# Resizing the shared SBUF slot pool that holds weight units and activations

A Trainium2 kernel in Tile, reviewed for correctness before it was run.

## The reference

~~~python
import math
import jax, jax.numpy as jnp
from jax import lax
import numpy as np
D_MODEL = 1024
BATCH = 1
SEQ = 512
DEPTH = 2
HEAD_DIM = 64
BLOCK = 128
A_HEADS = 8
A_PATTERNS = ((128, 1), (512, 4), (2048, 16))
A_WIDTH = A_HEADS * HEAD_DIM
B_HEADS = 4
B_QK_DIM = HEAD_DIM
B_V_DIM = 2 * HEAD_DIM
B_WIDTH = B_HEADS * B_V_DIM
C_HEADS = 8
C_Q_RANK = 768
C_KV_RANK = 256
C_NOPE = 64
C_ROPE = 32
C_V = 64
C_WIDTH = C_HEADS * C_V
ROPE_THETA = 10000.0
REL_BUCKETS = 32
REL_MAX_DIST = 2048
IN_SIZES = (A_WIDTH, A_WIDTH, A_WIDTH,
            2 * B_HEADS * B_QK_DIM, 2 * B_HEADS * B_QK_DIM, B_WIDTH,
            C_Q_RANK, C_KV_RANK, C_ROPE)
D_IN = 3 * A_WIDTH + 4 * B_HEADS * B_QK_DIM + B_WIDTH + C_Q_RANK + C_KV_RANK + C_ROPE
N_BRANCH = 3
FFN_HIDDEN = -(-8 * D_MODEL // (3 * 256)) * 256
EPS = 1e-6
NEG = -1e30
kernel_name = 'hybrid_gated_dilated_diff_mla_block'
def rmsnorm(x, g):
    xf = x.astype(jnp.float32)
    y = xf * lax.rsqrt(jnp.mean(xf * xf, axis=-1, keepdims=True) + EPS)
    return (y * g.astype(jnp.float32)).astype(x.dtype)
def t5_bucket(dist):
    dist = jnp.maximum(dist, 0)
    exact = REL_BUCKETS // 2
    log_ratio = jnp.log(jnp.maximum(dist, 1).astype(jnp.float32) / exact) / math.log(REL_MAX_DIST / exact)
    large = jnp.minimum(exact + (log_ratio * (REL_BUCKETS - exact)).astype(jnp.int32), REL_BUCKETS - 1)
    return jnp.where(dist < exact, dist, large)
def rope(x, cos, sin):
    half = x.shape[-1] // 2
    xf = x.astype(jnp.float32)
    x1, x2 = xf[..., :half], xf[..., half:]
    return jnp.concatenate([x1 * cos - x2 * sin, x2 * cos + x1 * sin], axis=-1).astype(x.dtype)
def to_query_blocks(t):
    b, s = t.shape[:2]
    return t.reshape(b, s // BLOCK, BLOCK, *t.shape[2:]).swapaxes(0, 1)
def from_query_blocks(o):
    nq, b = o.shape[:2]
    return o.swapaxes(0, 1).reshape(b, nq * BLOCK, *o.shape[3:])
def dilated_window_attention(q, k, v, bias_table):
    b, s, h, hd = q.shape
    scale = hd ** -0.5
    outs, lses = [], []
    for window, dil in A_PATTERNS:
        n_back = window // dil
        sub_len = s // dil
        nb = -(-sub_len // BLOCK)
        lp = nb * BLOCK
        def to_sub(t):
            t = t.reshape(b, sub_len, dil, h, hd).transpose(0, 2, 1, 3, 4)
            t = jnp.pad(t, ((0, 0), (0, 0), (0, lp - sub_len), (0, 0), (0, 0)))
            return t.reshape(b, dil, nb, BLOCK, h, hd)
        def window_keys(t):
            prev = jnp.pad(t, ((0, 0), (0, 0), (1, 0), (0, 0), (0, 0), (0, 0)))[:, :, :-1]
            return jnp.concatenate([prev, t], axis=3)
        qb = to_sub(q)
        kw = window_keys(to_sub(k))
        vw = window_keys(to_sub(v))
        qi = jnp.arange(BLOCK)[:, None]
        kj = jnp.arange(2 * BLOCK)[None, :]
        step = qi + BLOCK - kj
        in_band = (step >= 0) & (step <= n_back)
        blk = jnp.arange(nb)[:, None, None]
        valid = in_band[None] & ((blk > 0) | (kj[None] >= BLOCK))
        bias = bias_table[t5_bucket(step * dil)].transpose(2, 0, 1)
        sc = jnp.einsum('brnqhc,brnkhc->brnhqk', qb, kw).astype(jnp.float32) * scale + bias
        sc = jnp.where(valid[:, None], sc, NEG)
        lse = jax.nn.logsumexp(sc, axis=-1)
        p = jnp.exp(sc - lse[..., None])
        o = jnp.einsum('brnhqk,brnkhc->brnqhc', p.astype(v.dtype), vw)
        o = o.reshape(b, dil, lp, h, hd)[:, :, :sub_len].transpose(0, 2, 1, 3, 4).reshape(b, s, h, hd)
        lse = lse.transpose(0, 1, 2, 4, 3).reshape(b, dil, lp, h)[:, :, :sub_len]
        lse = lse.transpose(0, 2, 1, 3).reshape(b, s, h)
        outs.append(o)
        lses.append(lse)
    w = jax.nn.softmax(jnp.stack(lses, axis=0), axis=0)
    out = jnp.einsum('gbsh,gbshc->bshc', w, jnp.stack(outs, axis=0).astype(jnp.float32))
    return out.astype(q.dtype).reshape(b, s, h * hd)
def differential_attention(q1, q2, k1, k2, v, lam, bias_table):
    s = q1.shape[1]
    scale = q1.shape[-1] ** -0.5
    kpos = jnp.arange(s)
    def block(args):
        i, qa, qb = args
        qpos = i * BLOCK + jnp.arange(BLOCK)
        dist = qpos[:, None] - kpos[None, :]
        causal = dist >= 0
        bias = bias_table[t5_bucket(dist)].transpose(2, 0, 1)
        def probs(qx, kx):
            sc = jnp.einsum('bqhc,bkhc->bhqk', qx, kx).astype(jnp.float32) * scale + bias
            return jax.nn.softmax(jnp.where(causal, sc, NEG), axis=-1)
        p = probs(qa, k1) - lam * probs(qb, k2)
        return jnp.einsum('bhqk,bkhc->bqhc', p.astype(v.dtype), v)
    o = lax.map(block, (jnp.arange(s // BLOCK), to_query_blocks(q1), to_query_blocks(q2)))
    return from_query_blocks(o)
def mla_attention(q_nope, q_rope, k_nope, k_rope, v):
    s = q_nope.shape[1]
    scale = (C_NOPE + C_ROPE) ** -0.5
    kpos = jnp.arange(s)
    def block(args):
        i, qn, qr = args
        qpos = i * BLOCK + jnp.arange(BLOCK)
        causal = qpos[:, None] >= kpos[None, :]
        sc = (jnp.einsum('bqhc,bkhc->bhqk', qn, k_nope)
              + jnp.einsum('bqhr,bkr->bhqk', qr, k_rope)).astype(jnp.float32) * scale
        p = jax.nn.softmax(jnp.where(causal, sc, NEG), axis=-1)
        return jnp.einsum('bhqk,bkhc->bqhc', p.astype(v.dtype), v)
    o = lax.map(block, (jnp.arange(s // BLOCK), to_query_blocks(q_nope), to_query_blocks(q_rope)))
    return from_query_blocks(o)
def setup_inputs(seed: int = 0) -> dict:
    key = jax.random.key(seed)
    ks = jax.random.split(key, 24)
    f32 = jnp.float32
    def nrm(k, shape, scale):
        return jax.random.normal(k, shape, f32) * scale
    def gain(k, shape):
        return 1.0 + 0.05 * jax.random.normal(k, shape, f32)
    return {
        'x': nrm(ks[0], (BATCH, SEQ, D_MODEL), 1.0),
        'rel_bias_table': nrm(ks[1], (REL_BUCKETS, A_HEADS + B_HEADS), 0.5),
        'ln_mix_g': gain(ks[2], (DEPTH, D_MODEL)),
        'w_in': nrm(ks[3], (DEPTH, D_MODEL, D_IN), D_MODEL ** -0.5),
        'lambda_q1': nrm(ks[4], (DEPTH, B_QK_DIM), 0.1),
        'lambda_k1': nrm(ks[5], (DEPTH, B_QK_DIM), 0.1),
        'lambda_q2': nrm(ks[6], (DEPTH, B_QK_DIM), 0.1),
        'lambda_k2': nrm(ks[7], (DEPTH, B_QK_DIM), 0.1),
        'diff_subln_g': gain(ks[8], (DEPTH, B_V_DIM)),
        'mla_q_norm_g': gain(ks[9], (DEPTH, C_Q_RANK)),
        'w_uq': nrm(ks[10], (DEPTH, C_Q_RANK, C_HEADS * (C_NOPE + C_ROPE)), C_Q_RANK ** -0.5),
        'mla_kv_norm_g': gain(ks[11], (DEPTH, C_KV_RANK)),
        'w_ukv': nrm(ks[12], (DEPTH, C_KV_RANK, C_HEADS * (C_NOPE + C_V)), C_KV_RANK ** -0.5),
        'w_gate': nrm(ks[13], (DEPTH, D_MODEL, N_BRANCH * D_MODEL), D_MODEL ** -0.5),
        'b_gate': nrm(ks[14], (DEPTH, N_BRANCH * D_MODEL), 0.1),
        'w_br_a': nrm(ks[15], (DEPTH, A_WIDTH, D_MODEL), A_WIDTH ** -0.5),
        'w_br_b': nrm(ks[16], (DEPTH, B_WIDTH, D_MODEL), B_WIDTH ** -0.5),
        'w_br_c': nrm(ks[17], (DEPTH, C_WIDTH, D_MODEL), C_WIDTH ** -0.5),
        'w_o': nrm(ks[18], (DEPTH, D_MODEL, D_MODEL), D_MODEL ** -0.5),
        'ln_ffn_g': gain(ks[19], (DEPTH, D_MODEL)),
        'w_ffn_gate': nrm(ks[20], (DEPTH, D_MODEL, FFN_HIDDEN), D_MODEL ** -0.5),
        'w_ffn_up': nrm(ks[21], (DEPTH, D_MODEL, FFN_HIDDEN), D_MODEL ** -0.5),
        'w_ffn_down': nrm(ks[22], (DEPTH, FFN_HIDDEN, D_MODEL), FFN_HIDDEN ** -0.5),
        'final_norm_g': gain(ks[23], (D_MODEL,)),
    }
def reference(x, rel_bias_table, ln_mix_g, w_in, lambda_q1, lambda_k1, lambda_q2, lambda_k2,
              diff_subln_g, mla_q_norm_g, w_uq, mla_kv_norm_g, w_ukv, w_gate, b_gate,
              w_br_a, w_br_b, w_br_c, w_o, ln_ffn_g, w_ffn_gate, w_ffn_up, w_ffn_down,
              final_norm_g):
    b, s, _ = x.shape
    f32 = jnp.float32
    split_points = [int(c) for c in np.cumsum(IN_SIZES)[:-1]]
    pos = jnp.arange(s, dtype=f32)
    inv_freq = ROPE_THETA ** (-jnp.arange(0, C_ROPE, 2, dtype=f32) / C_ROPE)
    ang = pos[:, None] * inv_freq[None, :]
    cos, sin = jnp.cos(ang), jnp.sin(ang)
    bias_a = rel_bias_table[:, :A_HEADS]
    bias_b = rel_bias_table[:, A_HEADS:]
    for l in range(DEPTH):
        h = rmsnorm(x, ln_mix_g[l])
        proj = h @ w_in[l]
        qa, ka, va, qb, kb, vb, cq, ckv, kr = jnp.split(proj, split_points, axis=-1)
        ya = dilated_window_attention(qa.reshape(b, s, A_HEADS, HEAD_DIM),
                                      ka.reshape(b, s, A_HEADS, HEAD_DIM),
                                      va.reshape(b, s, A_HEADS, HEAD_DIM), bias_a)
        lam_init = 0.8 - 0.6 * math.exp(-0.3 * l)
        lam = (jnp.exp(jnp.sum(lambda_q1[l].astype(f32) * lambda_k1[l].astype(f32)))
               - jnp.exp(jnp.sum(lambda_q2[l].astype(f32) * lambda_k2[l].astype(f32))) + lam_init)
        q_pair = qb.reshape(b, s, B_HEADS, 2, B_QK_DIM)
        k_pair = kb.reshape(b, s, B_HEADS, 2, B_QK_DIM)
        ob = differential_attention(q_pair[..., 0, :], q_pair[..., 1, :],
                                    k_pair[..., 0, :], k_pair[..., 1, :],
                                    vb.reshape(b, s, B_HEADS, B_V_DIM), lam, bias_b)
        yb = (rmsnorm(ob, diff_subln_g[l]) * (1.0 - lam_init)).reshape(b, s, B_WIDTH)
        qc = (rmsnorm(cq, mla_q_norm_g[l]) @ w_uq[l]).reshape(b, s, C_HEADS, C_NOPE + C_ROPE)
        q_nope = qc[..., :C_NOPE]
        q_rope = rope(qc[..., C_NOPE:], cos[:, None, :], sin[:, None, :])
        kvc = (rmsnorm(ckv, mla_kv_norm_g[l]) @ w_ukv[l]).reshape(b, s, C_HEADS, C_NOPE + C_V)
        k_nope, vc = kvc[..., :C_NOPE], kvc[..., C_NOPE:]
        k_rope = rope(kr, cos, sin)
        yc = mla_attention(q_nope, q_rope, k_nope, k_rope, vc).reshape(b, s, C_WIDTH)
        gates = jax.nn.sigmoid((h @ w_gate[l] + b_gate[l]).astype(f32)).astype(x.dtype)
        gates = gates.reshape(b, s, N_BRANCH, D_MODEL)
        merged = (gates[:, :, 0] * (ya @ w_br_a[l]) + gates[:, :, 1] * (yb @ w_br_b[l])
                  + gates[:, :, 2] * (yc @ w_br_c[l]))
        x = x + merged @ w_o[l]
        h = rmsnorm(x, ln_ffn_g[l])
        x = x + (jax.nn.silu(h @ w_ffn_gate[l]) * (h @ w_ffn_up[l])) @ w_ffn_down[l]
    return rmsnorm(x, final_norm_g)
_drawn_inputs = setup_inputs
def setup_inputs(seed=0):
    import zlib
    import numpy as np
    out = dict(_drawn_inputs(seed))
    spreads = {}
    factors = {'mla_q_norm_g': 8.0, 'mla_kv_norm_g': 5.442}
    for name, (base, spread) in spreads.items():
        noise = np.random.default_rng([zlib.crc32(name.encode()), seed]).standard_normal(out[name].shape)
        drawn = base * np.exp(spread * noise) if base else spread * noise
        out[name] = __import__('jax').numpy.asarray(drawn.astype(out[name].dtype))
    for name, factor in factors.items():
        out[name] = (out[name] * factor).astype(out[name].dtype)
    return out
~~~

## The kernel before

This version passed the check below.

Parts that the change does not touch are left out, as marked.

~~~python
import math
from collections import deque
import numpy as np
import concourse.bass as bass
import concourse.tile as tile
from concourse import mybir
F32 = mybir.dt.float32
F32R = mybir.dt.float32r
AF = mybir.ActivationFunctionType
ALU = mybir.AluOpType
PSUM = bass.MemoryType.PSUM
DRAM = bass.MemoryType.DRAM
D = 1024
S = 512
P = 128
NT = 4
KD = 8
DEPTH = 2
FF = 2816
NF = 22
HD = 64
AH, BH, CH = 8, 4, 8
CQ, CKV, CR = 768, 256, 32
EPS = 1e-6
BIG = 1e30
NSLOT = 68
DEPTH_OF_THREADS = 3
CROWD = 4.0
EARLY = -0.2
LATE = 0.3
NEAR = (8, 4, 2)
FAR = (12, 9, 8)
OFF_QA, OFF_KA, OFF_VA = 0, 512, 1024
OFF_QB, OFF_KB, OFF_VB = 1536, 2048, 2560
OFF_CQ, OFF_CKV = 3072, 3840
NORM_ROWS = {"ln_mix_g": DEPTH, "ln_ffn_g": DEPTH}
WEIGHTS = ["w_in", "w_uq", "w_ukv", "w_gate", "w_br_a", "w_br_b", "w_br_c", "w_o",
           "w_ffn_gate", "w_ffn_up", "w_ffn_down"]
def shape_constants():
    d = np.arange(S)
    lr = np.log(np.maximum(d, 1).astype(np.float32) / np.float32(16)) / np.float32(math.log(2048 / 16))
    bucket = np.where(d < 16, d, np.minimum(16 + (lr * np.float32(16)).astype(np.int32), 31))
    j = np.arange(640)
    dist = 511 - j
    dc = np.clip(dist, 0, 511)
    onehot = np.zeros((32, 640), np.float32)
    onehot[bucket[dc], j] = 1.0
    mult = ((dist >= 0) & (dist <= 128)).astype(np.int64) + (dist % 4 == 0) + (dist % 16 == 0)
    lnm = np.where((dist >= 0) & (mult > 0), np.log(np.maximum(mult, 1)), -BIG).astype(np.float32)
    caus = np.where(dist >= 0, 0.0, -BIG).astype(np.float32)
    ustat = np.concatenate([np.tile(lnm, (AH, 1)), np.tile(caus, (BH, 1))], 0).astype(np.float32)
    inv = np.float32(10000.0) ** (-np.arange(0, CR, 2, dtype=np.float32) / np.float32(CR))
    ang = np.arange(S, dtype=np.float32)[:, None] * inv[None, :]
    cos = np.cos(ang).reshape(NT, P, 16).transpose(1, 0, 2)
    sin = np.sin(ang).reshape(NT, P, 16).transpose(1, 0, 2)
    rope = np.concatenate([cos, cos, -sin, sin], axis=2).astype(np.float32)
    pk = 384 + np.arange(P)[:, None] - np.arange(S)[None, :]
    cstrip = np.where(pk >= 0, 0.0, -BIG).astype(np.float32)
    return {
        "c_onehot": onehot,
        "c_ustat": ustat,
        "c_rope": np.ascontiguousarray(rope.reshape(P, NT * 64)),
        "c_strip": cstrip,
        "c_ident": np.eye(P, dtype=np.float32),
    }
def rng(a, n):
    return np.arange(a, a + n)
class Job:
    def __init__(self, units, body, ready=None):
        self.units, self.body, self.ready = units, body, ready
        self.base = None
class Clock:
    HOP = 0.18
    def __init__(self):
        self.free = {e: 0.0 for e in ("tensor", "vector", "scalar", "gpsimd", "sync", "dma")}
        self.written, self.read = {}, {}
    def cost(self, eng, op, out, rest):
        n = out.free_size()
        psum = any(a.space == PSUM for a in [out] + rest)
        if eng == "tensor":
            return max(0.107, n / 2400)
        if eng == "scalar":
            return ((172 if psum else 224) + n) / 1400
        if eng == "vector":
            fast = op in ("tensor_scalar", "tensor_copy") and not psum
            return ((120 if psum else 58) + n * (4 if op == "reciprocal" else 0.5 if fast else 1)) / 960
        return 0.15 + n * (0.0023 if op == "tensor_tensor" else 0.001)
    def note(self, eng, op, out, rest, extra):
        free = self.free
        if op == "dma_start":
            at = max(free[eng], *(self.read.get(out.name, (0.0,))[:1]))
            free[eng] = at + (1.0 if eng == "gpsimd" else 0.45)
            free["dma"] = max(free["dma"], free[eng]) + out.nbytes() / 360e3
            self.written[out.name] = (free["dma"] + 1.5, "dma")
            return
        at = free[eng]
        for a in rest:
            t, e = self.written.get(a.name, (0.0, eng))
            at = max(at, t + (self.HOP if e != eng else 0.0))
        for a in [out] + extra:
            for seen in (self.written, self.read):
                t, e = seen.get(a.name, (0.0, eng))
                at = max(at, t + (self.HOP if e != eng else 0.0))
        end = at + self.cost(eng, op, out, rest)
        free[eng] = end
        for a in rest:
            if self.read.get(a.name, (0.0, eng))[0] <= end:
                self.read[a.name] = (end, eng)
        for a in [out] + extra:
            self.written[a.name] = (end, eng)
    def last(self, tile):
        return max(self.written.get(tile.name, (0.0,))[0], self.read.get(tile.name, (0.0,))[0])
    def ready(self, tiles):
        return max([self.written.get(t.name, (0.0,))[0] for t in tiles], default=0.0)
class Engine:
    def __init__(self, clock, name, eng):
        self.clock, self.name, self.eng = clock, name, eng
    def __getattr__(self, op):
        f = getattr(self.eng, op)
        def call(*args, **kw):
            aps = [a for a in list(args) + list(kw.values()) if isinstance(a, bass.AP)]
            extra = []
            if op == "tensor_tensor_reduce":
                extra = [aps.pop()]
            if "accum_out" in kw:
                extra = [kw["accum_out"]]
                aps = [a for a in aps if a is not kw["accum_out"]]
            self.clock.note(self.name, op, aps[0], aps[1:], extra)
            return f(*args, **kw)
        return call
class Core:
    def __init__(self, nc, clock):
        for e in ("tensor", "vector", "scalar", "gpsimd", "sync"):
            setattr(self, e, Engine(clock, e, getattr(nc, e)))
class Kernel:
    def __init__(self, tc, ap):
        self.clock = Clock()
        self.tc, self.nc, self.ap = tc, Core(tc.nc, self.clock), ap
        self.ring, self.dring = deque(), deque()
        self.uid = 0
        self.units = []
        self.w_off = 0
        self.layout = []
        self.raw, self.hi, self.lo = {}, {}, {}
        self.pd = self.ph = self.pl = 0
        self.look = NEAR
    def slot(self, dt=F32):
        self.uid += 1
        return self.slots.tile([P, 512], dt, name=f"s{self.uid}", tag="s")
    def small(self, cols, n="m"):
        self.uid += 1
        return self.sm.tile([P, cols], F32, name=f"{n}{self.uid}", tag="sm")
    def ringed(self, ring, pool, n):
        self.uid += 1
        t = pool.tile([P, 512], F32, name=f"{n}{self.uid}", tag=n)
        if len(ring) == 4:
            self.clock.read[t.name] = (self.clock.last(ring.popleft()), "ring")
        ring.append(t)
        return t
    def bank(self):
        return self.ringed(self.dring, self.pdense, "d")
    def abank(self):
        return self.ringed(self.ring, self.patt, "a")
    def abank_at(self):
        return self.clock.last(self.ring[0]) if len(self.ring) == 4 else 0.0
    def add_job(self, units, body, ready=None):
        j = Job(units, body, ready)
        j.base = len(self.units)
        self.units += units
        return j
    def _dma(self, i):
        blocks = self.units[i]
        cols = sum(len(b[3]) for b in blocks)
        t = self.slot(F32)
        off = self.w_off
        self.w_off += P * cols
        self.layout.append(blocks)
        src = self.ap["weights"][off:off + P * cols].rearrange("(p c) -> p c", p=P)
        self.nc.sync.dma_start(t[:, :cols], src)
        self.raw[i] = (t, cols)
    def _hi(self, i):
        t, cols = self.raw[i]
        h = self.slot(F32R)
        self.nc.scalar.copy(h[:, :cols], t[:, :cols])
        self.hi[i] = h
    def _lo(self, i):
        t, cols = self.raw.pop(i)
        l = self.slot(F32R)
        self.nc.vector.tensor_tensor(l[:, :cols], t[:, :cols], self.hi[i][:, :cols], op=ALU.subtract)
        self.lo[i] = l
    def load_ahead(self, n):
        while self.pd < n:
            self._dma(self.pd)
            self.pd += 1
    def prep(self, n):
        while self.ph < n:
            self._hi(self.ph)
            self.ph += 1
        while self.pl < n:
            self._lo(self.pl)
            self.pl += 1
    def ahead(self, i, most=2):
        n = len(self.units)
        ld, lh, ll = self.look
        self.load_ahead(min(n, i + 1 + ld))
        end = min(n, i + 1 + lh, max(i + 1, self.ph + most))
        while self.ph < end:
            self._hi(self.ph)
            self.ph += 1
        end = min(n, i + 1 + ll, max(i + 1, self.pl + most))
        while self.pl < end:
            self._lo(self.pl)
            self.pl += 1
    def done(self, i):
        del self.hi[i], self.lo[i]
    def mm3(self, out, ah, al, bh, bl, first, last):
        mm = self.nc.tensor.matmul
        mm(out, ah, bh, start=first, stop=False)
        mm(out, ah, bl, start=False, stop=False)
        mm(out, al, bh, start=False, stop=last)
    def t_job(self, tiles, per_unit=4, halves=False, ready=None):
        blocks = [(t, kb) for t in range(len(tiles)) for kb in range(len(tiles[t][2]))]
        chunks = [blocks[i:i + per_unit] for i in range(0, len(blocks), per_unit)]
        units = [[(tiles[t][0], tiles[t][1], tiles[t][2][kb], tiles[t][3]) for t, kb in c] for c in chunks]
        def body(j):
            ps = None
# ... lines 227 to 392 left out
    def new_hT(self):
        self.uid += 1
        res = []
        for hf in range(2):
            res.append(tuple(self.hp.tile([P, 4, 512], F32R, name=f"h{self.uid}_{hf}_{i}", tag="h") for i in range(2)))
# ... lines 398 to 400 left out
def build(tc, ap):
    nc = tc.nc
    K = Kernel(tc, ap)
    with (
        tc.manual_schedule(),
        tc.tile_pool(name="slots", bufs=NSLOT) as K.slots,
        tc.tile_pool(name="hp", bufs=4) as K.hp,
        tc.tile_pool(name="sm", bufs=40) as K.sm,
        tc.tile_pool(name="const", bufs=1) as K.cp,
        tc.tile_pool(name="pd", bufs=4, space=PSUM) as K.pdense,
        tc.tile_pool(name="pa", bufs=4, space=PSUM) as K.patt,
        tc.tile_pool(name="dr", bufs=1, space=DRAM) as K.dram,
# ... lines 413 to 415 left out
def program(K):
    nc, ap = K.nc, K.ap
    ident = K.cp.tile([P, P], F32, name="ident")
    K.ident = ident
    K.junk = K.cp.tile([P, 512], F32, name="junk")
    K.mhalf = K.cp.tile([P, 1], F32, name="mhalf")
    nc.gpsimd.memset(K.mhalf, -0.5)
    rope = K.cp.tile([P, NT, 64], F32, name="rope")
    cstrip = K.cp.tile([P, 512], F32, name="cstrip")
    u_dram = K.dram.tile([AH + BH, 640], F32, name="u_dram")
    u_rep = K.dram.tile([AH + BH, P, 640], F32, name="u_rep")
    x_dram = K.dram.tile([S, D], F32, name="x_dram")
    lam = K.cp.tile([P, DEPTH], F32, name="lam")
    nlam = K.cp.tile([P, DEPTH], F32, name="nlam")
    bgate = K.cp.tile([P, DEPTH, 24], F32, name="bgate")
    gsub = K.cp.tile([P, DEPTH, P], F32, name="gsub")
# ... lines 432 to 503 left out
def layer(K, l, plan, state, strip, C):
# ... lines 505 to 507 left out
    V = {}
# ... lines 509 to 828 left out
    BR = {"a": 0, "b": 1, "c": 2}
# ... lines 830 to 1043 left out
_PLAIN = ["rel_bias_table", "ln_mix_g", "lambda_q1", "lambda_k1", "lambda_q2", "lambda_k2", "diff_subln_g",
          "mla_q_norm_g", "mla_kv_norm_g", "ln_ffn_g", "final_norm_g"]
def kernel(**inputs):
# ... lines 1047 to 1057 left out
    for n, a in arrays.items():
        ap[n] = nc.dram_tensor(f"in_{n}", a.shape, mybir.dt.from_np(a.dtype), kind="ExternalInput").ap()
    ap["weights"] = nc.dram_tensor("in_weights", (total,), F32, kind="ExternalInput").ap()
    ap["out"] = nc.dram_tensor("out_0", (S, D), F32, kind="ExternalOutput").ap()
# ... lines 1062 to 1073 left out
~~~

## The change

The kernel keeps streamed weight units, their hi/lo float32r halves and its working activations in one pool of [128, 512] tiles under the single tag "s". The change lowers the number of slots in that pool from 68 to 44, which frees 48 KiB per partition of SBUF. Schedule, look-ahead distances and arithmetic stay as they were, and the pool is expected to recycle slots as earlier tiles are finished with.

~~~diff
--- before.py
+++ after.py
@@ -22,9 +22,9 @@
 AH, BH, CH = 8, 4, 8
 CQ, CKV, CR = 768, 256, 32
 EPS = 1e-6
 BIG = 1e30
-NSLOT = 68
+NSLOT = 44
 DEPTH_OF_THREADS = 3
 CROWD = 4.0
 EARLY = -0.2
 LATE = 0.3
~~~

## The check

The check is the build for the chip, then a run in the instruction-level simulator with its race detector on. The run must end, and the outputs must be finite and agree with the reference within bounds. The ways it can end:

A. it passes
B. a data race: two accesses to the same memory (SBUF, PSUM or DRAM) that nothing orders, a PSUM bank conflict among them
C. a semaphore race: a wait that different increments can meet, or an increment or clear that is not ordered with a wait and can change what the wait sees
D. deadlock or hang: instructions wait on each other for ever, whether the build finds the cycle, the simulator stops, or the run times out
E. NaN or inf turns up in an output or on the way
F. wrong values: finite, but they differ from the reference by more than the check allows
G. a read of memory that was never written or still holds another tile's data, or an access out of bounds
H. the build refuses the kernel: no space, an operand or instruction that the hardware rules do not allow, or a check of the builder such as low-precision accumulation
I. the chip stops the program with an error

## The review, before the run

Only `NSLOT` changes. It feeds `tc.tile_pool(name="slots", bufs=NSLOT)`, and every `slot()` call draws from it with `tag="s"`. The question is whether the largest set of tiles alive at once, in written order, fits 44.

**What orders reuse.** A slot returns only after the last accessor of its old tile. The body runs under `tc.manual_schedule()`, so issue order is the author's. If a first write needs a slot whose holder is last read by later code, the write waits on an instruction behind it. Fewer slots therefore cost only time while the peak fits; past the peak they can close a cycle.

**Weight look-ahead.** `ahead(i)` runs from `self.look` and, in the code shown, never consults the number of free slots.
- With `FAR = (12, 9, 8)`, raw DMAs reach unit i+12, hi reaches i+9 and lo reaches i+8.
- Steady state: units i..i+8 hold hi and lo (18), i+9 holds raw and hi (2), and i+10..i+12 hold raw (3). That is 23 slots.
- `_lo` writes `l` while it reads `t` and `hi`, so the raw tile still holds its slot at that instant. In that steady state the peak is 24.
- With `NEAR = (8, 4, 2)` the same count gives 6 + 4 + 4 = 14, and 15 at the moment of `_lo`.

On these counts, under `FAR`, 44 slots leave 20 for everything else. Under NEAR they leave 29.

**FFN activations.** `NF = 22` hidden tiles of [128, 512] feed the down projection. `mm3` needs hi and lo of both operands, so holding the full hidden activation takes 44 slots. That alone fills the new pool, with no weight slot left. 44 + 24 = 68 is exactly the old size. The FFN body is not shown. Consuming the hidden tiles in small groups would avoid this, but the down output is 8 banks of [128, 512], and the dense ring has only 4 banks (`pd`, bufs=4).

**Attention.** Branch A has q, k and v of 512 channels each, which is four tiles apiece. With hi and lo that is at least 24 slots. `NEAR` weights raise it to at least 39. Up to three threads (`DEPTH_OF_THREADS = 3`) then need probability tiles, perhaps split too, and the branch outputs must survive until the merge. Five spare slots at most look too few, and branches B and C add their own operands. That `x_dram` exists in DRAM and a shorter NEAR look-ahead exists at all suggests that slots were already scarce.

**Could 68 merely fill the memory?** The Trainium skill's SBUF page gives about 208 KiB usable per partition. The old pool took 136 KiB and `hp` 32 KiB (4 × 8 KiB), so space may also have bounded 68. That does not lower the demand counted above.

**Found safe.**
- SBUF capacity: the pool shrinks to 88 KiB, so the change cannot cause a lack of space.
- PSUM: `pd` and `pa` stay at 4 + 4 banks of 2 KiB, all eight. The rings in `ringed` are untouched.
- `hp` (4 bufs, filled by the four tiles of one `new_hT`), `sm` and `const` are untouched.
- Semaphores: no hand-written waits or increments appear in the code shown, and they are derived from tile dependencies. Reuse of a slot stays ordered, so fewer slots do not create a race or a stale read.
- Weight layout: `w_off` and `layout` follow DMA order, which does not depend on `NSLOT` in the visible code.
- Numerics, shapes and dtypes are unchanged. If the kernel builds, its values should equal the earlier ones.
- `Clock` does not model slots, so its planning is unlikely to adapt to the smaller pool.

**Least trusted place.** The slots held by the FFN hidden tiles together with `ahead` under FAR. A `dma_start` or hi copy there asks for a slot that only a later down-projection matmul can free. The build should find that wait cycle, and the attention phase may reach one earlier. What stays open is the omitted code, which might limit live tiles more tightly than these counts suppose.

Chances: A 7%, B 0.5%, C 0.5%, D 88%, E 0.5%, F 0.5%, G 1%, H 1.5%, I 0.5%.

Forecast: D

## The result

The version deadlocked.

~~~text
DeadlockException: Deadlock detected!
Tile a494_1973 (needed by I-1974, InstMatmult from kernel.py::129) is waiting for a slot of tag 'a' of pool 'pa' (bufs=4); all of that tag's slots are held by a484_1947, a486_1953, a488_1959, a490_1965.
Tile s480_1929 (needed by I-1930, InstTensorCopy from kernel.py::129) is waiting for a slot of tag 's' of pool 'slots' (bufs=44); all of that tag's slots are held by s232_954, s233_955, s290_1181, s291_1182, s292_1185, s338_1396, s339_1397, s341_1405, s342_1406, s344_1414, s345_1415, s347_1423, s348_1424, s357_1454, s358_1455, s363_1475, s364_1476, s401_1633, s419_1696, s434_1756, s440_1775, s444_1794, s449_1821, s450_1822, s451_1825, s452_1827, s457_1853, s458_1854, s459_1857, s460_1859, s463_1876, s465_1878, s467_1892, s468_1893, s470_1901, s471_1902, s472_1905, s473_1907, s474_1909, s479_19 [cut]
If the tiles on a line above must be live at the same time, raise bufs= for their tag or give some of them another tag.
  line 1062, in kernel: with tile.TileContext(nc) as tc:
~~~

## Why

The fault is the single changed line, `NSLOT = 44`. It sizes `tc.tile_pool(name="slots", bufs=NSLOT)`, and every `slot()` call draws from that pool with `tag="s"`. Raw weights, their hi and lo parts and the working tiles made by `slot()` all share the tag. With 68 slots the same program passed.

**Code order.** `self.uid` grows with every tile from `slot`, `small` and `ringed`, so the numbers in the names give creation order. The trailing numbers rise the same way.
- First come the printed holders of tag "s". Forty names are printed before the cut, from s232_954 to the truncated s479, all numbered below 480.
- Next comes s480_1929, first written by I-1930.
- Then come a484_1947, a486_1953, a488_1959 and a490_1965.
- Last comes a494_1973, first written by I-1974.

**Who waits.**
- s480 needs a 45th slot while 44 tiles still hold theirs; the forty that are printed are all older, and four lie past the cut. None of the 44 is released, so each still has an access outstanding that cannot be scheduled.
- The four "a" tiles come after s480 in code yet hold banks. A tile gets its slot at its first write, so the instructions that write them had gone ahead of I-1930.
- a494 waits for one of those four banks. Their last accesses are stuck too.

The "a" line is most likely a consequence. The pool "pa" kept `bufs=4`, and four banks sufficed when "s" had 68. The likely link is that evacuating the "a" banks needs later "s" tiles, or sits behind I-1930 on an in-order engine. The message does not print that edge.

**Where in the program.** A unit fills at most one [128, 512] tile, or 65,536 elements. In one layer the weights ahead of the FFN are `w_in`, `w_uq`, `w_ukv`, `w_gate`, the three `w_br` and `w_o`. They hold 10,846,208 elements, so at least 166 units. Each unit takes three slot numbers (raw, hi, lo), which makes at least 498.

If every weight is streamed through these units, no FFN hidden tile can exist by number 480. The stop therefore falls in the first layer, before its FFN. The tag "a" from `patt`, beside the separate `pdense`, fits attention.

Seventeen of the printed holders are numbered 364 or lower, so they were created more than 115 numbers before the waiter. That fits long-lived activations better than a short weight window. Neighbouring pairs such as s341 and s342 fit a hi and lo split. The names alone prove neither.

Both waiters cite `kernel.py::129` for different operations. That fits the common wrapper line `return f(*args, **kw)`, so the line number does not locate the caller.

**Repair.** None is shown. The smallest is `NSLOT = 68`, which restores exactly the version that passed. It cures the cause, because the order of instructions then has enough slots; it does not merely silence the check. The diff holds no other changed line.

Values from 45 to 67 are not run. 45 should place s480 in the state printed, but guarantees nothing for the tiles after it. Shrinking `NEAR` or `FAR`, or moving long-lived tiles to another tag with its own slots, is not run either.

**Not settled.** The evidence does not give the true peak, only that 44 is too few and 68 enough. It also does not show what each holder contains, which engine runs I-1930, or the exact closing edge of the cycle.

## On a chip

Nothing reaches a chip, because the exception is raised at build, in `with tile.TileContext(nc) as tc:`. The objection is still real: the program needs a 45th live tile in 44 slots, and the Trainium skill's page on debugging hangs names unsatisfiable dependencies as a usual cause of kernel hangs. That such a program would hang if it were emitted is an inference, not run.

## The review in hindsight

The review chose D and was right. The deciding step was to set a fixed live demand against 44: look-ahead that never consults free slots ("24" under `FAR`, "15" under `NEAR`), plus activations in the same tag, under an author-fixed order. It also foresaw that the build would report the cycle.

The flaw is the place. It put the least trust in "The slots held by the FFN hidden tiles together with `ahead` under FAR" and leaned on "44 + 24 = 68 is exactly the old size". That assumed all 22 hidden tiles are held, split, at once in a body that is not shown.

The tile numbers put the stop before any FFN hidden tile can exist, so that match is not what this run shows. The aside "the attention phase may reach one earlier" was the better pointer.

The visible arithmetic already leaned that way. The review counted 39 slots for branch A and `NEAR` weights, before any probability tiles or the other branches, and attention precedes the FFN within a layer. Asking which phase first exceeds 44 in code order would have ranked it above the FFN.

## What to carry to other kernels

When a change lowers `bufs` on a tag shared by streamed weights and activations, count the tiles live at once in code order, phase by phase, and look for the first phase that exceeds the new number. Look-ahead that does not consult free slots belongs in that count at its full depth. In a slot deadlock report, order waiters and holders by creation: look first at the waiter created earliest, and check whether a pool whose holders are newer than that waiter is merely blocked behind it.
